# A change to a kernel

A Trainium2 kernel in raw Bass. Each change is traced through the code before it is run; then its result is given, and at the end why.

## The inputs

From the reference program:

~~~python
D_MODEL = 1024
BATCH = 1
SEQ = 512
DEPTH = 1
MEM_LEN = 256
HEAD_DIM = 64
ATTN_WIDTH = D_MODEL // 2
N_Q_HEADS = ATTN_WIDTH // HEAD_DIM
N_KV_HEADS = N_Q_HEADS // 4
Q_PER_KV = N_Q_HEADS // N_KV_HEADS
WINDOW = 128
BLOCK = 128
CONV_CH = D_MODEL // 4
CONV_WIDTH = 31
MEM_WIDTH = D_MODEL // 4
N_MEM_HEADS = MEM_WIDTH // HEAD_DIM
MIX_WIDTH = ATTN_WIDTH + CONV_CH + MEM_WIDTH
ROPE_THETA = 500000.0
ROPE_DIM = HEAD_DIM // 4
D_FF = 256 * math.ceil(8 * D_MODEL / 3 / 256)
EPS = 1e-6
Q_COLS = N_Q_HEADS * HEAD_DIM
KV_COLS = N_KV_HEADS * HEAD_DIM
GLU_COLS = 2 * CONV_CH
MQ_COLS = N_MEM_HEADS * HEAD_DIM
IN_COLS = Q_COLS + 2 * KV_COLS + GLU_COLS + MQ_COLS
SPLITS = [Q_COLS, Q_COLS + KV_COLS, Q_COLS + 2 * KV_COLS, Q_COLS + 2 * KV_COLS + GLU_COLS]
DEPTH_2 = 2
N_MIXERS = 2
N_HEADS = 16
N_KV_HEADS_2 = 4
GROUP = N_HEADS // N_KV_HEADS_2
IDX_HEADS = 8
IDX_DIM = 64
TOPK_MAX = 256
Q_BLOCK = 128
ROPE_THETA_2 = 10000.0
CONV_WIDTH_2 = 3
NORM_EPS = 1e-6
def setup_inputs(seed=0):
    out = dict(first_inputs(seed))
    for name, value in second_inputs(seed + 1).items():
        if name != "x":
            out[name + "_2"] = value
    return out
def setup_inputs(seed=0):
    import zlib
    import numpy as np
    out = dict(_drawn_inputs(seed))
    spreads = {}
    factors = {'g_q': 7.972,
     'g_k': 7.877,
     'sinks': 64.0,
     'b_dw': 3.859,
     'g_conv_ln': 2.918,
     'b_conv_ln': 8.0,
     'g_mem': 8.0,
     'g_mq': 8.0,
     'g_mk': 8.0,
     'norm1_g_2': 4.602,
     'norm2_g_2': 7.299,
     'attn_q_norm_g_2': 8.0,
     'attn_k_norm_g_2': 8.0,
     'idx_k_ln_g_2': 8.0,
     'idx_k_ln_b_2': 8.0}
    for name, (base, spread) in spreads.items():
        noise = np.random.default_rng([zlib.crc32(name.encode()), seed]).standard_normal(out[name].shape)
        drawn = base * np.exp(spread * noise) if base else spread * noise
        out[name] = __import__('jax').numpy.asarray(drawn.astype(out[name].dtype))
    for name, factor in factors.items():
        out[name] = (out[name] * factor).astype(out[name].dtype)
    return out
~~~

## The kernel

This version passes the check below. Parts that the changes do not touch are left out, as marked.

~~~python
from contextlib import ExitStack
import math
import numpy as np
import concourse.bass as bass
from concourse import mybir
ALU = mybir.AluOpType
ACT = mybir.ActivationFunctionType
F32 = mybir.dt.float32
F32R = mybir.dt.float32r
BF16 = mybir.dt.bfloat16
I32 = mybir.dt.int32
AX_X = mybir.AxisListType.X
P = 128
T = 512
D = 1024
KC = D // P
# ... lines 17 to 19 left out
TT = T // P
# ... lines 21 to 23 left out
RING = 4
LEAD = 3
WT = KC * P
DOWN_CUTS = (0, 6, 12, 17, 22)
UP_JOBS = 2 * FC
DOWN_JOBS = 4 * KC
# ... lines 30 to 49 stand in the diff
PAD_A = CONV_A - 1
PAD_B = CONV_B - 1
# ... lines 52 to 60 left out
PI_B = float(np.float32(np.round((TWO_PI - PI_A) * 2 ** 21) / 2 ** 21))
PI_C = float(np.float32(TWO_PI - PI_A - PI_B))
# ... lines 63 to 80 left out
    def at(self, key):
        assert self.keys[self.given] == key, (key, self.keys[self.given])
        self.given += 1
        return self.sem
def build(nc, A, out):
    ctx = ExitStack()
    with ctx:
# ... lines 88 to 136 left out
        ones = keep("ones", P)
        cols = keep("cols", NCOLS)
        modc = keep("modc", 2 * 6 * KC)
# ... lines 140 to 155 left out
        c_over = over[:, :, KC - 1, :]
        c_apart = ada_raw[:, 2 * T:4 * T].rearrange("p (s t) -> p s t", s=2)
        c_room = nc.dram_tensor("c_room", (P, 2 * T), F32).ap().rearrange("p (s t) -> p s t", s=2)
        ada_tile = (ada_raw[:, 0:2 * T].rearrange("p (s t) -> p s t", s=2), over[:, :, KC - 2, :], over[:, :, KC - 3, :])
        tab_one, tab_two, tab_sin, tab_cos = (ada_raw[:, n * T:(n + 1) * T] for n in range(4))
        def bank(n):
            return ps[:, n * T:(n + 1) * T]
        def chunk(t, k, width=T):
            return t[:, k * width:(k + 1) * width]
        def col(name, n=0, count=1):
            at = COLS[name][0] + n
            return cols[:, at:at + count]
# ... lines 168 to 174 left out
        TILES_A = ["g0", "a0", "kA", "g1", "a1", "vA", "qA0", "qA1", "qA2", "qA3", "mq0", "mq1",
                   "mk0", "mk1", "mv0", "mv1"]
        TILES_B = ["ki", "wi", "qi0", "qi1", "qi2", "qi3", "vB0", "vB1", "kB0", "kB1"] + [f"qB{t}" for t in range(8)]
        first_job, at = {}, 0
        for stage, count in (("ffn0", UP_JOBS + DOWN_JOBS), ("mixA", len(TILES_A)), ("outA", KC),
                             ("ffn1", UP_JOBS + DOWN_JOBS), ("mixB", len(TILES_B)), ("outB", KC),
                             ("ffn2", UP_JOBS + DOWN_JOBS), ("mixC", 3 * KC), ("outC", KC),
                             ("ffn3", UP_JOBS + DOWN_JOBS)):
# ... lines 183 to 217 left out
        ada_done = sem("ada_done")
# ... lines 219 to 243 left out
        RAW = {n: first_job[stage] for n, stage in enumerate(("ffn0", "mixA", "ffn1", "mixB", "ffn2", "mixC", "ffn3"))}
        RAW_PAIRS = {n: 2 if n == 0 else 1 for n in RAW}
# ... lines 246 to 253 stand in the diff
            same = [q for q in range(r) if ADA_SLOTS[q] == ADA_SLOTS[r]]
            return same[-1] if same else None
        def raw_halves(n):
            return (raw2_hi, raw2_lo) if n == 4 else (h_hi, h_lo)
        def shift_of(n):
            return modc[:, 3 * (n - 3) * KC:(3 * (n - 3) + 1) * KC]
        def shift_sum(n, s):
            return tmp[:, 3 * T + s * P:3 * T + s * P + (8 if n == 3 and s == 1 else P)]
# ... lines 262 to 271 left out
        HEADS = [t for t in TILES_A + TILES_B if has_norm(t) or has_rope(t)]
# ... lines 273 to 275 left out
        def step_of_rope(t):
            if t == "ki":
                return 6
            at = (TILES_A if t in TILES_A else TILES_B).index(t)
            return at + 4 if t[0] == "k" else at + 2
# ... lines 281 to 287 stand in the diff
        sq_read = Marks(sem("sq_read"), SQUARES)
        h_scaled = Marks(sem("h_scaled"), SCALED)
# ... lines 290 to 297 left out
        h_roped = Marks(sem("h_roped"), ROPES)
# ... lines 299 to 323 left out
        evac = Marks(sem("evac"), [t for t in TILES_A + TILES_B if is_token_major(t) or t == "ki" or t[0] == "g"])
# ... lines 325 to 406 left out
        TOP_EARLY = sum(before + between for before, between in TOPS_AT.values())
        TAPS_AT = {2: 3, 3: 3, 4: 6, 5: 6, 6: 5, 7: 6, 8: 3, 9: 5, 10: 5, 11: 4, 12: 3}
        LATE_TAPS = 2 * CONV_A - sum(TAPS_AT.values())
# ... lines 410 to 416 left out
        TAB = ["ang", "turns", "whole", "r1p", "r1", "r2p", "r2", "r3p", "r3", "clamp"]
        d_conv = Marks(sem("d_conv"), [(t, c) for c in range(2) for t in range(CONV_A)])
# ... lines 419 to 426 stand in the diff
                        ("tabB", "sin"), ("tabB", "abs"), ("tabB", "cos"), "stdB"])
        shift_acc = Marks(sem("shift_acc"), [(n, q, k) for n in SHIFTED for q in range(2) for k in range(KC)])
        g_misc = Marks(sem("g_misc"), [("tabA", s) for s in ["pos"] + TAB] + ["mem_sq", "mem_sum4", "mem_sum2", "mem_sum"] +
                       [("tabB", s) for s in ["pos"] + TAB])
        p_misc = Marks(sem("p_misc"), ["mem_total", "mem_spread", "conv_total", "conv_var", "conv_spread", "shift3", "ki_total", "shift4", "shift5", "shift6"])
# ... lines 432 to 446 left out
        def after(eng, marks, key):
            eng.wait_ge(marks.sem, marks.value[key])
# ... lines 449 to 469 left out
        def half_of(n, name):
            slot = {"A11": 0, "A12": 0, "S3": 1, "S2": 2, "S4": 2, "S1": 3, "A22": 3}[name]
            at = ((first_job[f"ffn{n}"] + slot) % RING) * WT
            return at + (HW if name in ("A12", "S4", "A22") else 0)
        def raw_half(n, u, which):
            slot = (unit_job(n, u) + which // 2) % RING
# ... lines 476 to 511 left out
        def _(sp):
            def load(first, i, step, src):
                slot, width = first % RING, src.shape[-1]
                sp.wait_ge(w_lo_done, i * step + (first + 1))
                sp.dma_start(w_raw[:, slot * WT:slot * WT + width], src).then_inc(w_in[slot], 16)
# ... lines 517 to 550 left out
            def swap_halves(t):
# ... lines 552 to 564 left out
                for head in range(0, P, HD):
                    for to, of in ((head, head + half), (head + half, head)):
                        sp.dma_start(turned(t)[to:to + half, :], straight(t)[of:of + half, :]).then_inc(rot_sem(t)[0], 16)
# ... lines 568 to 593 left out
        def _(pool):
            def c_again(stage):
                pool.wait_ge(c_stored, 16)
                pool.wait_ge(ada_done, ADA_FIRST[stage])
                pool.dma_start(c_row(stage), c_room).then_inc(c_in, 16)
            def ada_load(r):
                slot = ADA_SLOTS[r]
                if ada_before(r) is not None:
                    pool.wait_ge(ada_done, ada_before(r) + 1)
                pool.dma_start(ada_tile[slot], A["ada_w"][r].rearrange("p (s t) -> p s t", s=2)).then_inc(ada_in[slot], 16)
            def ada_rows(n):
                stage = f"ffn{n}"
                pool.wait_ge(job_done, first_job[stage] + UP_JOBS + RING)
                if n == 0:
                    pool.dma_start(c_over, A["c_row"].rearrange("p (s t) -> p s t", s=2)).then_inc(c_in, 16)
                else:
                    c_again(stage)
                placed = False
                for r in range(ADA_FIRST[stage], ADA_FIRST[stage] + ADA_COUNT[stage]):
# ... lines 613 to 615 left out
                            after(pool, a_misc, (("tabA", "tabB")[n], "cos"))
                    ada_load(r)
# ... lines 618 to 628 stand in the diff
                pool.wait_ge(w_hi_done, first + 1)
                pool.wait_ge(w_lo_done, first + RING)
                for half in range(2):
                    at = slot * WT + half * WT // 2
                    low = pool.tensor_tensor(w_lo[:, at:at + WT // 2], w_raw[:, at:at + WT // 2],
                                             f32(w_hi[:, at:at + WT // 2]), ALU.subtract)
                low.then_inc(w_lo_done, 1)
            def tables(which, positions, freq, turn):
                pool.wait_ge(hid_done, (turn - 1) * FC + 12)
                if turn == 2:
                    after(pool, h_roped, "qA3")
                    pool.wait_ge(ada_done, ADA_FIRST["ffn1"])
# ... lines 641 to 652 left out
                pool.tensor_scalar(tab_two, tab_one, 1.0 / TWO_PI, ROUNDER, ALU.mult, ALU.add).then_inc(did("turns"), 1)
# ... lines 654 to 662 left out
            tables("tabA", "positions", col("freq_a"), 1)
            ada_rows(0)
            for j in range(LEAD):
                split(first_job["mixA"] + j)
# ... lines 667 to 671 left out
            def halve_memory(part, done, before):
                after(pool, g_misc, before)
# ... lines 674 to 683 stand in the diff
                    pool.tensor_tensor(qA[:, :], memx[:, :], memx[:, :], ALU.mult).then_inc(g_misc.at("mem_sq"), 1)
                    halve_memory(4, "mem_sum4", "mem_sq")
# ... lines 686 to 688 left out
                if j == 11:
                    after(pool, a_misc, "mem_hi")
# ... lines 691 to 698 stand in the diff
                        after(pool, g_kept, group)
                        to, _ = group_places(True, group)
                        high, _ = group_places(False, group)
                        kept = kept_turned(group).rearrange("p (k t) -> p k t", k=2)
                        pool.tensor_tensor(to, kept, f32(high), ALU.subtract).then_inc(g_low.at(group), 1)
# ... lines 704 to 720 stand in the diff
                    after(pool, i_sum, (1, 5))
                if j == 11:
                    after(pool, i_sum, (2, 1))
# ... lines 724 to 734 stand in the diff
                for n, ((s_hi, s_lo), (m_hi, m_lo)) in enumerate(pairs):
                    if ready:
# ... lines 737 to 739 left out
                    mm = pe.matmul(dest, s_lo, m_hi, start=False, stop=last and n == len(pairs) - 1)
# ... lines 741 to 748 left out
            def norm_total(n):
                pe.wait_ge(ss_done, (KC + 1) * (n + 1))
                for b in range(TT):
                    mm = pe.matmul(bank(6)[:, b:b + 1], ssum[:, b * P:(b + 1) * P], ones[:, 0:1], start=True, stop=True)
                mm.then_inc(total_done, 1)
            def idle(count):
                for _ in range(count):
                    pe.matmul(bank(7)[:, 0:P], ones[:, :], ones[:, :], start=True, stop=True)
            def norm_spread(n):
                if n == 0:
                    pe.wait_ge(identity_in, 16)
                pe.wait_ge(rstd_done, n + 1)
                for b in range(TT):
# ... lines 762 to 776 stand in the diff
                    for k in range(KC):
                        pe.wait_ge(raw_lo_done, n * KC + k + 1)
# ... lines 779 to 784 left out
                        if k < KC - 1 and last:
                            mm.then_inc(raw_read, 1)
                        if (pair, k) == TOTAL_AT.get(n):
# ... lines 788 to 793 stand in the diff
                hid_hi, hid_lo, _, t_hi, t_lo, _, _ = places(n)
                def up(i, first=False, normed_first=None):
# ... lines 796 to 1017 left out
            def pair_score(pair, q_of, k_of, ident, mask):
# ... lines 1019 to 1021 left out
                to = scores_of(pair, n)
# ... lines 1023 to 1047 left out
            def pair_values(pair, pT, width, values_of):
# ... lines 1049 to 1054 left out
                for half in range(2):
                    at = (2 * (X % 2) + half) * width
                    slot = 2 * (X % 2) + half
# ... lines 1058 to 1080 left out
            def betweenA(m, part):
# ... lines 1082 to 1087 left out
                if part == 0 and m == 6:
# ... lines 1089 to 1092 left out
                    mm.then_inc(p_misc.at("mem_total"), 1)
                if part == 1 and m == 7:
# ... lines 1095 to 1099 left out
                    mm.then_inc(p_misc.at("mem_spread"), 1)
# ... lines 1101 to 1103 left out
            def sumsA(u):
                if u == LATE_TAPS + 2:
# ... lines 1106 to 1108 left out
                    mm.then_inc(p_misc.at("conv_total"), 1)
                if u == LATE_TAPS + 9:
# ... lines 1111 to 1113 left out
                    mm.then_inc(p_misc.at("conv_var"), 1)
                if u == len(PAIRS_A) + 2:
# ... lines 1116 to 1121 left out
                    mm.then_inc(p_misc.at("conv_spread"), 1)
# ... lines 1123 to 1171 left out
            def betweenB(m, part):
# ... lines 1173 to 1176 left out
                if part == 0 and m == 3:
                    after(pe, evac, "ki")
                    pe.matmul(bank(6), matsB[:, P:2 * P], kraw[:, :], start=True, stop=True)\
                        .then_inc(p_misc.at("ki_total"), 1)
# ... lines 1181 to 1191 left out
                tile_job(TILES_B, "mixB", m, 3, betweenB)
# ... lines 1193 to 1234 left out
        def _(act):
            def split(first, i, step, width=WT):
                slot = first % RING
                cut = slice(slot * WT, slot * WT + width)
                act.wait_ge(w_in[slot], i * (16 * step // RING) + 16 * (first // RING + 1))
                act.wait_ge(job_done, i * step + (first + 1))
                act.activation(w_hi[:, cut], w_raw[:, cut], ACT.Copy).then_inc(w_hi_done, 1)
# ... lines 1242 to 1283 left out
            def ffn(n, shift, next_gain=None):
# ... lines 1285 to 1346 left out
                def second_high_of(u, i, which):
                    act.wait_ge(w_sum_done, i * 8 + (4 * nth_unit(n, u) + W_SUM[("S4", "S1")[which]]))
                    act.wait_ge(job_done, i * 4 + (unit_job(n, u - 1) + 1 + which + RING))
                    at, slot = half_of(n, ("S2", "S1")[which]), (unit_job(n, u) + which) % RING
                    act.activation(w_hi[:, at:at + WT], w_raw[:, slot * WT:(slot + 1) * WT], ACT.Copy).then_inc(w_hi_done, 1)
# ... lines 1352 to 1388 left out
                def early_down(s):
                    job, m = J + UP_JOBS + s, nth_unit(n, FC - 1)
                    slot = job % RING
                    act.wait_ge(w_in[slot], 16 * (job // RING + 1))
# ... lines 1393 to 1420 left out
                def down(i, last, by_parts=False, first=False, ends=False):
                    for s in range(8):
# ... lines 1423 to 1426 left out
                        if first and s == 3 and n == 0:
                            act.wait_ge(c_in, 16)
                            act.activation(c_over, c_over, ACT.Silu).then_inc(c_ready, 1)
# ... lines 1430 to 1499 left out
            def query_std(which, count):
                mine = [QUERIES[which == "B"].index(t) for t in TURNED_SQUARES if t[1] == which]
                first, last = 2 * TT * mine[0], 2 * TT * (mine[-1] + 1)
# ... lines 1503 to 1533 left out
            def group_high(group):
                after(act, o_turned, group)
                to, of = group_places(False, group)
                act.activation(to, of, ACT.Copy).then_inc(g_hi.at(group), 1)
# ... lines 1538 to 1556 left out
            act.activation(sink8[:, :], col("sinks", 0, 8), ACT.Copy).then_inc(a_misc.at("sink8"), 1)
# ... lines 1558 to 1687 left out
            ffn(2, modc[:, 3 * KC:4 * KC], geff[:, 2 * KC:3 * KC])
            norm(5, modc[:, 6 * KC:7 * KC])
            J = first_job["mixC"]
            for i in range(2):
                for q in range(12):
# ... lines 1693 to 1695 left out
                    if (i, q) == (0, 0):
                        after(act, d_misc, "c_scaled")
# ... lines 1698 to 1700 left out
                        act.wait_ge(z_done, i * 4 + (l + 1))
                        act.activation(chunk(c_sb, l % 2), bank(q % 4), ACT.Copy).then_inc(c_done, 1)
# ... lines 1703 to 1708 stand in the diff
        @block.vector
        def _(dve):
            def split(first, i=0, step=4, width=WT):
                slot = first % RING
                cut = slice(slot * WT, slot * WT + width)
                dve.wait_ge(w_hi_done, i * step + (first + 1))
                dve.tensor_tensor(w_lo[:, cut], w_raw[:, cut], f32(w_hi[:, cut]), ALU.subtract).then_inc(w_lo_done, 1)
            def lead(first, i=0, step=4):
                if first + LEAD < JOBS or step > 4:
                    split(first + LEAD, i, step)
            def sum_x(r, j, parity):
                dve.wait_ge(sq_done, j + (8 * r + 1))
                dve.wait_ge(ss_done, j + ((KC + 1) * r + 1))
                dve.tensor_tensor(ssum[:, :], ssum[:, :], chunk(tmp, parity), ALU.add).then_inc(ss_done, 1)
# ... lines 1723 to 1736 left out
            def shift_through(n, q):
                job, acc = RAW[n] + q, shift_sum(n, q)
                width, at = acc.shape[-1], (job % RING) * WT
                dve.wait_ge(w_hi_done, job + 1)
                for k in range(KC):
                    w = w_raw[:, at + k * width:at + (k + 1) * width]
                    if k == 0:
                        dve.tensor_scalar(acc, w, shift_of(n)[:, 0:1], None, ALU.mult).then_inc(shift_acc.at((n, q, k)), 1)
                    else:
                        after(dve, shift_acc, (n, q, k - 1))
                        dve.scalar_tensor_tensor(acc, w, shift_of(n)[:, k:k + 1], acc, ALU.mult, ALU.add)\
                            .then_inc(shift_acc.at((n, q, k)), 1)
            def norm(n, gain, shift):
# ... lines 1750 to 1767 left out
                for k in range(KC + 1):
# ... lines 1769 to 1777 left out
                    if k:
                        dve.wait_ge(h_hi_done, KC * n + k)
                        dve.scalar_tensor_tensor(chunk(h_lo, k - 1), fresh(n, k - 1, ring), shift[:, k - 1:k],
                                                 f32(chunk(h_hi, k - 1)), ALU.add, ALU.subtract)\
# ... lines 1782 to 1785 left out
                if n in SHIFTED:
                    after(dve, p_misc, f"shift{n}")
                    for s in range(2):
                        width = shift_sum(n, s).shape[-1]
                        copied = dve.tensor_copy(shift_out(n, s)[0:width, :],
                                                 bank(7)[0:width, 8 + 2 * (n - 3) + s:9 + 2 * (n - 3) + s])
                    copied.then_inc(d_misc.at(f"shift{n}"), 1)
                if n % 2 == 0 and n // 2 in SEVEN:
                    dve.tensor_tensor(shift_gap[:, :], shift[:, 0:KC // 2], shift[:, KC // 2:KC], ALU.subtract)\
# ... lines 1795 to 1801 stand in the diff
                at = ADA_FIRST[stage] + r
                slot = ADA_SLOTS[at]
                dve.wait_ge(ada_in[slot], 16 * (ada_used(at) + 1))
                if stage == "ffn0":
# ... lines 1806 to 1813 stand in the diff
                hid_hi, hid_lo, hid_whole, t_hi, t_lo, t_sum, h_whole = places(n)
                def hidden_low(i, u):
# ... lines 1816 to 1819 left out
                def up(i, first=False):
                    for s in range(4):
# ... lines 1822 to 1835 left out
                        elif raw:
# ... lines 1837 to 1844 left out
                            else:
                                after(dve, d_misc, f"shift{2 * n}")
                                dve.scalar_tensor_tensor(chunk(tmp, 2 + u), chunk(tmp, 2 + u), shift_out(2 * n, 1),
                                                         chunk(tmp, u), ALU.add, ALU.mult).then_inc(hid_done, 1)
# ... lines 1849 to 1856 left out
                def t_sums(k):
# ... lines 1858 to 1863 left out
                    dve.scalar_tensor_tensor(t_room(t_sum, k, 2), near[:, high], shift_gap[:, k:k + 1], far[:, high],
                                             ALU.add, ALU.subtract).then_inc(t_sum_done, 1)
                    dve.wait_ge(t_sum_done, first + 1)
                    dve.scalar_tensor_tensor(t_room(t_sum, k, 1), far[:, high], up_shift, t_room(t_sum, k, 0),
                                             ALU.add, ALU.subtract).then_inc(t_sum_done, 1)
                    dve.wait_ge(t_sum_done, first + 3)
                    dve.scalar_tensor_tensor(t_room(t_sum, k, 3), far[:, low], up_shift, t_room(t_sum, k, 1),
                                             ALU.add, ALU.subtract).then_inc(t_sum_done, 1)
# ... lines 1872 to 1875 left out
                def third_sum(u, i):
# ... lines 1877 to 1880 left out
                    dve.tensor_tensor(sum_room(n), raw_half(n, u, 0), raw_half(n, u, 2), ALU.add).then_inc(w_sum_done, 1)
                def first_sum(u, i):
                    dve.wait_ge(w_sum_done, i * 8 + (4 * nth_unit(n, u) + W_SUM["S3"]))
                    dve.tensor_tensor(raw_half(n, u, 2), raw_half(n, u, 2), raw_half(n, u, 3), ALU.add).then_inc(w_sum_done, 1)
                def second_sum(u, i):
                    dve.wait_ge(first_lo_done, i * 2 + (nth_unit(n, u) + 1))
                    dve.wait_ge(w_sum_done, i * 8 + (4 * nth_unit(n, u) + W_SUM["S1"]))
                    dve.tensor_tensor(raw_half(n, u, 0), raw_half(n, u, 0), raw_half(n, u, 2), ALU.add).then_inc(w_sum_done, 1)
                def fourth_sum(u, i):
                    dve.wait_ge(w_sum_done, i * 8 + (4 * nth_unit(n, u) + W_SUM["S2"]))
                    dve.tensor_tensor(raw_half(n, u, 1), raw_half(n, u, 1), raw_half(n, u, 0), ALU.add).then_inc(w_sum_done, 1)
                def first_low_of(u, i):
                    at, slot = half_of(n, "A11"), unit_job(n, u) % RING
# ... lines 1894 to 1901 left out
                def second_low_of(u, i, which):
                    at, slot = half_of(n, ("S2", "S1")[which]), (unit_job(n, u) + which) % RING
# ... lines 1904 to 1913 left out
                def raw_both():
# ... lines 1915 to 1918 left out
                    else:
                        after(dve, d_misc, f"shift{2 * n}")
                        dve.scalar_tensor_tensor(chunk(hid_whole, 0), chunk(tmp, 2), shift_out(2 * n, 1), chunk(tmp, 0),
                                                 ALU.add, ALU.mult).then_inc(hid_done, 1)
# ... lines 1923 to 1929 left out
                def unit(i, e, last=False):
# ... lines 1931 to 1945 left out
                    dve.tensor_tensor(unit_bank(u, "e"), kept_part(u, "S3"), kept_part(u, "S1"), ALU.add).then_inc(up_sum_done, 1)
# ... lines 1947 to 1952 left out
                    dve.tensor_tensor(both, both, gate_banks(u), ALU.add).then_inc(gate_sum_done, 1)
# ... lines 1954 to 1964 left out
                def units():
# ... lines 1966 to 1995 left out
                    unit(UNITS // 2 - 1, 1, last=True)
                def down(i, last, by_parts=False, rows=(0,) * 8):
                    for s in range(8):
                        for r in range(sum(rows[:s]), sum(rows[:s + 1])):
                            ada_row(f"ffn{n}", sum(map(sum, ADA_AT[f"ffn{n}"][:i])) + r)
                        if last and s == 6:
                            if n == 0:
                                gains(0, "n1_0", 1)
# ... lines 2004 to 2014 stand in the diff
                                whole_low(u)
# ... lines 2016 to 2020 left out
                        if s % 4 == 3 and not by_parts:
                            t = s // 4
                            update_x(2 * n + 1, i * 2 + t, 4 + t, gates, J + UP_JOBS + s, i, 8)
                            if n < 3:
# ... lines 2025 to 2031 stand in the diff
                else:
# ... lines 2033 to 2039 left out
                if n < 3:
                    clear_sum(2 * n + 1)
                    for i in range(KC // 2):
                        down(i, i == KC // 2 - 1, by_parts=i == 0 and n in SEVEN, rows=ADA_AT[f"ffn{n}"][i])
# ... lines 2044 to 2048 left out
            def project(stage, r, gates, next_gain):
                J = first_job[stage]
                clear_sum(r)
                for i in range(KC // 4):
                    for s in range(4):
                        if stage == "outC" or i * 4 + s + LEAD >= KC:
                            if i * 4 + s + LEAD == KC:
                                dve.wait_ge(w_lo_done, J + KC + RING)
                            if r >= 4 and i * 4 + s + LEAD in (KC, KC + 1):
# ... lines 2058 to 2071 stand in the diff
                lead(J + 3, KC // 4 - 1)
            def ones_beside(v, count):
# ... lines 2074 to 2081 left out
            def head_norm(t, dest):
                W = M if t[:2] == "mk" else T
                after(dve, h_spread, t)
                if t == "ki":
                    dve.scalar_tensor_tensor(dest, dest, col("ln_g"), bank(5), ALU.mult, ALU.mult)\
                        .then_inc(d_misc.at("ki_g"), 1)
                    after(dve, d_misc, "ki_g")
                    dve.tensor_scalar(dest, dest, col("ln_b"), None, ALU.add).then_inc(h_normed.at(t), 1)
# ... lines 2090 to 2092 left out
            def head_rope(t, rop, dest):
# ... lines 2094 to 2100 left out
                dve.tensor_tensor(dest, chunk(rop, 0), chunk(rop, 1), ALU.add).then_inc(h_roped.at(t), 1)
# ... lines 2102 to 2110 left out
            def pair_max(pair, qns):
                n, q = keys_of(pair), query_column(pair)
                top_, shift = small2(0, pair), small2(1, pair)
# ... lines 2114 to 2124 left out
                if pair[0] != "win":
                    dve.tensor_tensor(shift, top_, qns[:, q:q + 2], ALU.mult).then_inc(u_negmax.at(pair), 1)
# ... lines 2127 to 2132 left out
                dve.scalar_tensor_tensor(shift, sink, -1.0, top_, ALU.mult, ALU.min).then_inc(u_negmax.at(pair), 1)
# ... lines 2134 to 2136 left out
            def keep_turned(pair, pT, width):
                X = PAIRS.index(pair)
# ... lines 2139 to 2159 left out
            def group_low(group):
                after(dve, g_hi, group)
                to, of = group_places(True, group)
                high, _ = group_places(False, group)
                dve.tensor_tensor(to, of, f32(high), ALU.subtract).then_inc(g_lo.at(group), 1)
# ... lines 2165 to 2173 left out
            dve.memset(ones[:, :], 1.0).then_inc(job_done, RING)
# ... lines 2175 to 2205 left out
            def conv_tap(t, c):
                src = glu[:, c * (PAD_A + T) + t:c * (PAD_A + T) + t + T]
                w = col("w_dw", c * CONV_A + t)
                if t == 0:
                    after(dve, glu_done, f"a{c}")
                    dve.tensor_scalar(bank(2 + c), src, w, col("b_dw", c), ALU.mult, ALU.add).then_inc(d_conv.at((t, c)), 1)
                else:
                    after(dve, d_conv, (t - 1, c))
                    dve.scalar_tensor_tensor(chunk(conv, c) if t >= LEAVES_BANK[c] else bank(2 + c), src, w,
                                             chunk(conv, c) if t > LEAVES_BANK[c] else bank(2 + c),
                                             ALU.mult, ALU.add).then_inc(d_conv.at((t, c)), 1)
# ... lines 2217 to 2259 left out
            def conv_part(u):
                if 1 <= u <= LATE_TAPS:
                    conv_tap(CONV_A - LATE_TAPS - 1 + u, 1)
                if u in (LATE_TAPS + 4, LATE_TAPS + 5):
                    after(dve, p_misc, "conv_total")
                    for c in [u - LATE_TAPS - 4]:
                        dve.scalar_tensor_tensor(chunk(conv, c), bank(5), -1.0 / (2 * P), chunk(conv, c), ALU.mult,
                                                 ALU.add).then_inc(d_misc.at(f"ctr{c}"), 1)
                if u == LATE_TAPS + 7:
                    after(dve, a_misc, "conv_sq1")
                    dve.tensor_tensor(chunk(hsA, 0), chunk(hsA, 0), chunk(hsA, 1), ALU.add).then_inc(d_misc.at("conv_sqs"), 1)
                if u == 26:
                    after(dve, a_misc, "conv_std")
                    dve.reciprocal(hrA[:, 64 + 32:64 + 32 + TT], hrA[:, 32:32 + TT]).then_inc(d_misc.at("conv_rstd"), 1)
# ... lines 2274 to 2290 left out
            dve.tensor_tensor(kraw[:, :], bank(0), ssum[:, :], ALU.mult).then_inc(d_misc.at("ki_scaled"), 1)
            dve.tensor_tensor(relu[0:8, 0:T], bank(1)[0:8, :], ssum[0:8, :], ALU.mult).then_inc(d_misc.at("wi_scaled"), 1)
            def index_sum(b, h):
# ... lines 2294 to 2301 left out
                else:
                    after(dve, i_sum, (b, h - 1))
                    dve.scalar_tensor_tensor(s, r, w, s, ALU.mult, ALU.add).then_inc(i_sum.at((b, h)), 1)
# ... lines 2305 to 2320 left out
            ones_beside(vB, 4 * TT).then_inc(d_misc.at("onesB"), 1)
            narrow("B", matsB, ident16B, mask16B)
            done = 0
            for m in range(2, len(TILES_B) + 1):
                if m == 2:
                    after(dve, p_misc, "ki_total")
                    dve.scalar_tensor_tensor(kraw[:, :], bank(6), -1.0 / HD, kraw[:, :], ALU.mult, ALU.add)\
                        .then_inc(d_misc.at("ki_ctr"), 1)
# ... lines 2329 to 2347 left out
            def topB(u):
                if u == 1:
                    head_rope("qB7", ropB, chunk(qB, 7))
                at = TOP_EARLY + sum(n for v, n in TOPS_IN_PAIRS.items() if v < u)
                for b, r in ROUND_LIST[at:at + TOPS_IN_PAIRS.get(u, 0)]:
                    take_top(b, r)
            query_inverse("B", 8 * len(QUERIES[1]), qscB, qnsB)
            attention(PAIRS_B, qnsB, pTB, T, osbB, topB)
            after(dve, d_misc, "geff1")
            project("outB", 4, modc[:, 2 * KC:3 * KC], geff[:, KC:2 * KC])
            ffn(2, geff[:, KC:2 * KC], modc[:, 3 * KC:4 * KC], modc[:, 5 * KC:6 * KC], geff[:, 2 * KC:3 * KC])
            norm(5, geff[:, 2 * KC:3 * KC], modc[:, 6 * KC:7 * KC])
            for l in range(2):
                dve.memset(zc[:, l * (PAD_B + T):l * (PAD_B + T) + PAD_B], 0.0)
            J = first_job["mixC"]
            for i in range(2):
# ... lines 2364 to 2369 stand in the diff
                        dve.tensor_tensor(zc[:, PAD_B:PAD_B + T], bank(1), ssum[:, :], ALU.mult)\
                            .then_inc(d_misc.at("z_scaled"), 1)
# ... lines 2372 to 2374 left out
                    if role == 1:
# ... lines 2376 to 2379 left out
                        if (i, q) == (0, 1):
                            after(dve, d_misc, "z_scaled")
                            dve.scalar_tensor_tensor(z, z, shift_out(5, 1), chunk(c_sb, 0), ALU.add, ALU.mult).then_inc(z_done, 1)
# ... lines 2383 to 2385 left out
                        for t in range(CONV_B):
# ... lines 2387 to 2391 left out
                            else:
                                dve.wait_ge(tap_done, i * 12 + (3 * l + t + 4))
                                dve.scalar_tensor_tensor(y, z, w, y, ALU.mult, ALU.add).then_inc(tap_done, 1)
# ... lines 2395 to 2431 left out
def layout(v):
# ... lines 2433 to 2465 left out
    w = np.concatenate([ug[:, :P], ua[:, :P], k, ug[:, P:], ua[:, P:], vv, q, mq, g["w_mem_kv"][0]], axis=1)
    a["w_mix"] = tiles(w)
    w = g["w_out"][0]
    a["w_out"] = tiles(np.concatenate([heads_apart(w[:512], 0, order), w[512:]], axis=0))
    w = g["attn_w_in_2"][0]
    q, k, vv, qi, ki, wi = np.split(w, [1024, 1280, 1536, 2048, 2112], axis=1)
    order = [h for pair in range(2) for r in range(4) for h in (8 * pair + r, 8 * pair + 4 + r)]
    q = heads_apart(q, 1, order)
    main = tiles(np.concatenate([ki, ki, qi, vv, k, q], axis=1))
    wt = np.zeros((1, P, WT), np.float32)
    wt[:, :, :KC * 8] = tiles(wi, 8)
    a["w_mix_b"] = np.concatenate([main[0:1], wt, main[1:]], axis=0)
    a["w_out_b"] = tiles(heads_apart(g["attn_w_out_2"][0], 0, order))
    b_gate, c_gate, uu = (tiles(t) for t in np.split(g["conv_w_in_2"][0], 3, axis=1))
# ... lines 2480 to 2486 stand in the diff
    import concourse.bacc as bacc
    from concourse.bass_utils import run_bass_kernel_spmd
    arrays = layout(inputs)
    nc = bacc.Bacc("TRN2", target_bir_lowering=False, num_devices=1)
    aps = {n: nc.dram_tensor(f"in_{n}", a.shape, mybir.dt.from_np(a.dtype), kind="ExternalInput").ap()
# ... lines 2492 to 2496 left out
    return np.ascontiguousarray(got.reshape(D, T).T).reshape(1, T, D)
~~~

## The check

Each version is built for the chip and then run in the instruction-level simulator with its race detector on. The run must end, and the outputs must be finite and agree with the reference within bounds. A version can fail by a data race, a semaphore race, a deadlock, NaN or inf, wrong values, a read of memory that it has not written, or a refusal by the build. The simulator fills memory that was never written with NaN and refuses most reads of bytes that still belong to an earlier tile.

## Change 1, to the kernel above

~~~diff
--- before.py
+++ after.py
@@ -30,20 +30,20 @@
 ADA_ROWS = 2 * 6 * KC
 ADA_AT = {
     "ffn0": ((0, 0, 0, 0, 1, 1, 1, 1), (1, 2, 1, 1, 2, 1, 2, 1), (1, 2, 1, 1, 2, 1, 2, 1), (1, 1, 1, 1, 0, 0, 0, 0)),
-    "outA": ((1, 1, 1, 1, 1, 1, 1, 1),),
-    "ffn1": ((0, 0, 0, 0, 1, 1, 1, 1), (1, 1, 1, 1, 1, 1, 1, 1), (1, 1, 1, 1, 1, 1, 1, 1), (1, 1, 0, 0, 0, 0, 0, 0)),
-    "outB": ((1, 1, 1, 1, 1, 0, 0, 0),),
+    "ffn1": ((0, 0, 0, 0, 1, 1, 1, 1), (1, 1, 1, 1, 1, 2, 1, 1), (1, 1, 1, 1, 1, 2, 1, 1), (1, 1, 0, 0, 0, 0, 0, 0)),
     "ffn2": ((0, 0, 0, 0, 1, 1, 1, 1), (1, 2, 1, 1, 1, 2, 1, 1), (1, 2, 1, 1, 1, 2, 1, 1), (1, 1, 0, 0, 0, 0, 0, 0)),
-    "outC": ((1, 1, 1, 1, 1, 0, 0, 0),),
+    "mixC": ((1, 0, 1) * 5 + (1, 1, 1, 1, 0, 1, 1, 0, 0),),
 }
 ADA_STAGES = list(ADA_AT)
 ADA_COUNT = {stage: sum(map(sum, at)) for stage, at in ADA_AT.items()}
 ADA_FIRST = {stage: sum(ADA_COUNT[t] for t in ADA_STAGES[:n]) for n, stage in enumerate(ADA_STAGES)}
 def ada_slots(stage):
-    if stage[:3] == "out":
+    if stage == "mixC":
         return (0,) * ADA_COUNT[stage]
     late = sum(ADA_AT[stage][3])
     return ((1, 2, 0) * 32)[:ADA_COUNT[stage] - late] + (1, 0, 1, 0)[:late]
+ADA_GROUPS = (0, 1, 4, 7, 2, 3, 5, 6, 8, 10, 9, 11)
+ADA_ORDER = [g * KC + k for g in ADA_GROUPS for k in range(KC)]
 ADA_SLOTS = sum((ada_slots(stage) for stage in ADA_STAGES), ())
 CONV_A = 31
 CONV_B = 3
@@ -246,8 +246,9 @@
         TOTAL_AT = {n: (0, 1) if n else (0, KC - 2) for n in RAW}
         SPREAD_AT = {n: (0, 2) if n else (1, 0) for n in RAW}
         SHIFTED = range(3, 7)
+        LEADS = (1, 2)
         def c_row(stage):
-            return c_apart if stage[:3] == "out" else c_over
+            return c_apart if stage == "mixC" else c_over
         def ada_used(r):
             return ADA_SLOTS[:r].count(ADA_SLOTS[r])
         def ada_before(r):
@@ -281,7 +282,6 @@
         def ropes_at(tiles, m):
             due = [t for t in tiles if has_rope(t) and step_of_rope(t) == m]
             return sorted(due, key=lambda t: t[0] != "k")
-        ROPES_A = [t for m in range(len(TILES_A) + 4) for t in ropes_at(TILES_A, m)]
         ROPES = [t for tiles in (TILES_A, TILES_B) for m in range(len(tiles) + 4) for t in ropes_at(tiles, m)]
         RINGED = [t for t in HEADS if has_rope(t) and t[0] == "q"]
         h_sq = Marks(sem("h_sq"), SQUARES)
@@ -419,8 +419,8 @@
         d_misc = Marks(sem("d_misc"),
                        ["geff0", "g0_scaled", "a0_scaled", "onesA", "ident16A", "mask16A", "mem_rstd"] +
                        [("mem", k) for k in range(KC)] +
-                       ["qinvA", "qscA", "qnsA", "ctr0", "ctr1", "conv_sqs", "conv_rstd", "conv_n0", "conv_n1", "geff1", "shift3", "ki_scaled", "wi_scaled", "onesB", "ident16B", "mask16B", "ki_ctr", "ki_g",
-                        "qinvB", "qscB", "qnsB", "geff2", "shift4", "geff3", "shift5", "c_scaled", "z_scaled", "shift6"])
+                       ["qinvA", "qscA", "qnsA", "ctr0", "ctr1", "conv_sqs", "conv_rstd", "conv_n0", "conv_n1", "geff1", "geff2", "shift3", "ki_scaled", "wi_scaled", "onesB", "ident16B", "mask16B", "ki_ctr", "ki_g",
+                        "qinvB", "qscB", "qnsB", "shift4", "geff3", "shift5", "c_scaled", "z_scaled", "shift6"])
         a_misc = Marks(sem("a_misc"),
                        ["sink8", ("tabA", "sin"), ("tabA", "abs"), ("tabA", "cos"), "mem_std", "mem_hi", "stdA",
                         "conv_sq0", "conv_sq1", "conv_std", "conv_y0", "conv_y1",
@@ -618,11 +618,6 @@
                     if n == 0 and r == 2:
                         pool.wait_ge(c_ready, 1)
                         pool.dma_start(c_room, c_over).then_inc(c_stored, 16)
-            def ada_beside(stage, tile):
-                if tile == 0:
-                    c_again(stage)
-                if tile < ADA_COUNT[stage]:
-                    ada_load(ADA_FIRST[stage] + tile)
             pool.wait_ge(raw_lo_done, KC)
             def split(first):
                 slot = first % RING
@@ -674,10 +669,6 @@
                 pool.tensor_tensor(qA[:, 0:part * M], qA[:, 0:part * M], qA[:, part * M:2 * part * M], ALU.add)\
                     .then_inc(g_misc.at(done), 1)
             for j in range(LEAD, len(TILES_A) + KC):
-                if j == len(TILES_A):
-                    after(pool, h_roped, ROPES_A[-1])
-                if j - len(TILES_A) - LEAD + 1 >= 0:
-                    ada_beside("outA", j - len(TILES_A) - LEAD + 1)
                 split(first_job["mixA"] + j)
                 if j == 5:
                     pool.wait_ge(stage_in, 32)
@@ -691,8 +682,6 @@
                     for k in range(4):
                         low = pool.tensor_tensor(chunk(mh_lo, k), chunk(memx, k), f32(chunk(mh_hi, k)), ALU.subtract)
                     low.then_inc(mem_low, 1)
-            for tile in range(KC - LEAD + 1, KC):
-                ada_beside("outA", tile)
             def turned_lows():
                 for group in GROUPS:
                     if low_by_pool(group):
@@ -704,17 +693,11 @@
             after(pool, h_roped, "qA3")
             tables("tabB", "positions_2", col("freq_b"), 2)
             ada_rows(1)
-            for j in range(LEAD):
-                split(first_job["mixB"] + j)
             pool.wait_ge(x_done, 32)
             pool.dma_start(matsB[:, :], A["mats"]).then_inc(stage_in, 16)
             for j in range(LEAD, len(TILES_B) + KC):
                 if j == len(TILES_B) + LEAD:
-                    after(pool, h_roped, "qB7")
-                    ada_beside("outB", 0)
                     turned_lows()
-                if j - len(TILES_B) - LEAD + 1 > 0:
-                    ada_beside("outB", j - len(TILES_B) - LEAD + 1)
                 if j == 9:
                     after(pool, h_roped, "qi3")
                 if j == 10:
@@ -724,11 +707,11 @@
                 if 15 <= j <= 20:
                     after(pool, h_roped, f"qB{j - 15}")
                 split(first_job["mixB"] + j)
-            for tile in range(KC - LEAD + 1, KC):
-                ada_beside("outB", tile)
+            after(pool, h_roped, "qB7")
             ada_rows(2)
-            for tile in range(KC):
-                ada_beside("outC", tile)
+            c_again("mixC")
+            for r in range(ADA_COUNT["mixC"]):
+                ada_load(ADA_FIRST["mixC"] + r)
         @block.tensor
         def _(pe):
             def product(ready, dest, pairs, first, last):
@@ -762,15 +745,15 @@
                     mm = pe.matmul(bank(6)[:, b * P:(b + 1) * P], token_rstd[:, b:b + 1].to_broadcast([P, P]), identity[:, :],
                                    start=True, stop=True)
                 mm.then_inc(spread_done, 1)
+            def shift_total(n):
+                after(pe, shift_acc, (n, 1, KC - 1))
+                for s in range(2):
+                    acc = shift_sum(n, s)
+                    mm = pe.matmul(bank(7)[0:acc.shape[-1], 8 + 2 * (n - 3) + s:9 + 2 * (n - 3) + s], acc, ones[:, 0:1],
+                                   start=True, stop=True)
+                mm.then_inc(p_misc.at(f"shift{n}"), 1)
             def first_two(js, n, pairs=1):
                 hi, lo = raw_halves(n)
-                if n in SHIFTED:
-                    after(pe, shift_acc, (n, 1, KC - 1))
-                    for s in range(2):
-                        acc = shift_sum(n, s)
-                        mm = pe.matmul(bank(7)[0:acc.shape[-1], 8 + 2 * (n - 3) + s:9 + 2 * (n - 3) + s], acc, ones[:, 0:1],
-                                       start=True, stop=True)
-                    mm.then_inc(p_misc.at(f"shift{n}"), 1)
                 for pair in range(pairs):
                     last = pair == pairs - 1
                     take(js + 2 * pair + 1)
@@ -788,6 +771,8 @@
                             norm_total(n)
                         if (pair, k) == SPREAD_AT.get(n):
                             norm_spread(n)
+                        if n in SHIFTED and (pair, k) == (0, KC - 2):
+                            shift_total(n)
             def ffn(n):
                 J = first_job[f"ffn{n}"]
                 N = 2 * n
@@ -1703,6 +1688,7 @@
                     if role == 2:
                         act.wait_ge(y_done, i * 4 + (l + 3))
                         act.activation(y_hi[:, bass.ds(i * (4 * T) + l * T, T)], chunk(tap, l % 2), ACT.Copy).then_inc(y_hi_done, 1)
+            act.wait_ge(ada_done, ADA_ROWS)
             after(act, d_misc, "geff3")
             project("outC", 6, geff[:, 3 * KC:4 * KC])
             ffn(3, modc[:, 9 * KC:10 * KC])
@@ -1795,7 +1781,7 @@
                         .then_inc(shift_gap_done, 1)
                     dve.wait_ge(shift_gap_done, SEVEN.index(n // 2) + 1)
             def gains(n, g, scale_at):
-                dve.wait_ge(ada_done, (scale_at + 1) * KC)
+                dve.wait_ge(ada_done, (ADA_GROUPS.index(scale_at) + 1) * KC)
                 dve.scalar_tensor_tensor(geff[:, n * KC:(n + 1) * KC], modc[:, scale_at * KC:(scale_at + 1) * KC], 1.0,
                                          col(g, 0, KC), ALU.add, ALU.mult).then_inc(d_misc.at(f"geff{n}"), 1)
             def ada_row(stage, r):
@@ -1806,8 +1792,9 @@
                     dve.wait_ge(c_ready, 1)
                 else:
                     dve.wait_ge(c_in, 16 * (ADA_STAGES.index(stage) + 1))
-                dve.tensor_tensor_reduce(ada_tile[slot], ada_tile[slot], c_row(stage), 1.0, col("ada_b", at), ALU.mult, ALU.add,
-                                         modc[:, at:at + 1]).then_inc(ada_done, 1)
+                to = ADA_ORDER[at]
+                dve.tensor_tensor_reduce(ada_tile[slot], ada_tile[slot], c_row(stage), 1.0, col("ada_b", to), ALU.mult, ALU.add,
+                                         modc[:, to:to + 1]).then_inc(ada_done, 1)
             def ffn(n, gain, shift, gates, next_gain=None):
                 norm(2 * n, gain, shift)
                 J = first_job[f"ffn{n}"]
@@ -2004,11 +1991,12 @@
                                 dve.wait_ge(c_stored, 16)
                             elif n == 1:
                                 gains(1, "n2_0", 4)
+                                gains(2, "n1_1", 7)
                             elif n == 2:
                                 gains(3, "n2_1", 10)
                         if last and n in (1, 2) and 8 - LEAD <= s < 10 - LEAD:
                             shift_through(2 * n + 1, s - (8 - LEAD))
-                        if not (last and (n != 2 and s >= 8 - LEAD or s == 7)):
+                        if not (last and (n not in LEADS and s >= 8 - LEAD or s == 7)):
                             split(J + UP_JOBS + s + LEAD, i, 8, down_width(s, by_parts, last))
                         if by_parts and s < 4:
                             for u in range(6 + 4 * s, 10 + 4 * s):
@@ -2025,7 +2013,7 @@
                                 sum_x(2 * n + 1, i * 2 + t, t)
                             if next_gain is not None:
                                 raw_low(2 * n + 1, i * 2 + t, next_gain)
-                        if last and n == 2 and s == 7:
+                        if last and n in LEADS and s == 7:
                             split(J + UP_JOBS + s + LEAD, i, 8)
                 if n in SEVEN:
                     units()
@@ -2058,14 +2046,10 @@
                                 shift_through(r, i * 4 + s + LEAD - KC)
                             if i * 4 + s < KC - 1:
                                 lead(J + s, i)
-                        for q in range(ADA_AT[stage][0][i * 4 + s]):
-                            ada_row(stage, sum(ADA_AT[stage][0][:i * 4 + s]) + q)
-                        if stage == "outB" and i * 4 + s == 6:
-                            gains(2, "n1_1", 7)
                         if stage == "outB" and i * 4 + s == 0:
-                            dve.wait_ge(ada_done, 3 * KC)
+                            dve.wait_ge(ada_done, 5 * KC)
                         if stage == "outC" and i * 4 + s == 0:
-                            dve.wait_ge(ada_done, 9 * KC)
+                            dve.wait_ge(ada_done, ADA_ROWS)
                         update_x(r, i * 4 + s, s, gates, J + s, i, 4)
                         sum_x(r, i * 4 + s, s % 2)
                         raw_low(r, i * 4 + s, next_gain)
@@ -2364,6 +2348,9 @@
                 for q in range(12):
                     if i or q:
                         lead(J + q, i, 12)
+                    tile = 12 * i + q
+                    for r in range(sum(ADA_AT["mixC"][0][:tile]), sum(ADA_AT["mixC"][0][:tile + 1])):
+                        ada_row("mixC", r)
                     if (i, q) == (0, 0):
                         dve.wait_ge(job_done, J + 2 + RING)
                         dve.tensor_tensor(chunk(c_sb, 0), bank(0), ssum[:, :], ALU.mult).then_inc(d_misc.at("c_scaled"), 1)
@@ -2480,7 +2467,7 @@
     a["w_mix_c"] = np.ascontiguousarray(np.stack([c_gate, uu, b_gate], axis=1)).reshape(3 * KC, P, WT)
     a["w_out_c"] = tiles(g["conv_w_out_2"][0])
     ada = [np.asarray(g["ada_w_2"][l]).T for l in range(2)]
-    a["ada_w"] = np.ascontiguousarray(np.concatenate(ada, axis=0)).reshape(ADA_ROWS, P, D)
+    a["ada_w"] = np.ascontiguousarray(np.concatenate(ada, axis=0).reshape(ADA_ROWS, P, D)[ADA_ORDER])
     a["c_row"] = np.ascontiguousarray(np.broadcast_to(g["c_2"].reshape(1, D), (P, D)))
     return a
 def kernel(**inputs):
~~~

### Trace

1. Hunks in order.
- ADA_AT: "outA/outB/outC" go, "mixC" comes with 24 entries, and ffn1 grows. ADA_GROUPS and ADA_ORDER are new.
- LEADS; c_row keyed on "mixC" (c_apart); ROPES_A deleted.
- d_misc: "geff2" moves next to "geff1".
- Pool: ada_beside, the mixB lead splits and the qB7/ROPES_A waits are removed; a qB7 wait and the mixC loads are added.
- PE: shift_total moves to k = KC-2 of first_two (bank 7, p_misc).
- ACT: waits ada_done ADA_ROWS before outC.
- DVE: gains threshold, ada_row target column, geff2 in ffn1, mixB lead splits, project waits, rows in mixC.
- layout: ada_w permuted.

2. Counts. ffn0 is 4+11+11+4 = 30. ffn1 is 4+9+9+2 = 24. ffn2 is 4+10+10+2 = 26. mixC is 10+6 = 16 over 15+9 = 24 tiles. The total is 96 = ADA_ROWS. Firsts are 0, 30, 54, 80. The DVE loop `tile = 12 * i + q` runs 0..23: tile 0 takes row 0, tile 1 none, tile 2 row 1, and tile 21 row 15. All rows are consumed.

3. Permutation. Row `at` of ada_w now holds natural row ADA_ORDER[at]. DVE uses `to = ADA_ORDER[at]` for both `col("ada_b", to)` and `modc[:, to:to + 1]`. ADA_GROUPS names each of 0..11 once, so every modc column is written once. The weights, bias and destination agree.

4. Is each modc group finished before it is read? Positions: groups 0,1,4,7,2,3 are rows 0..47, group 5 is 48..55, group 6 is 56..63, group 8 is 64..71, group 10 is 72..79, group 9 is 80..87 and group 11 is 88..95.
- gains(0) waits 16, gains(1) 24, gains(2) 32, gains(3) 80. At the ffn1 call 54 rows have been issued, and at the ffn2 call 80, since the last down puts its rows at s = 0, 1 and gains at s = 6. All can be met.
- outB's gates are group 2: `wait_ge(ada_done, 5 * KC)` = 40, exact.
- outC's gates are group 8, and its shift_through reads group 9: the wait for 96 covers both, as well as ffn3's groups 9 and 11.

5. Shift group 3 (rows 40..47) is read by norm(4) and shift_through(4), and no explicit wait for 48 is printed on DVE. Is it ordered? Row 47 is index 17 of ffn1, slot 0. Row 50, index 20, is the next in slot 0, and Pool waits `ada_before(r) + 1` = 48 before loading it. DVE waits on that ada_in before row 50, so from then on DVE has seen 48. ACT gets the same through geff1, which DVE increments later.

6. ffn2's gates (group 5, rows 48..55) straddle a stage: rows 54 and 55 run in ffn2 itself, at down i = 0, s = 4 and 5. update_x takes the gates per tile in `not by_parts` trips two tiles at a time, so tiles 6 and 7 belong to i = 3. The body of update_x is left out, so a per-tile gate column is its natural reading. For tiles 0 and 1, row 53 (slot 0) was loaded after ada_done 51, so rows 48 and 49 are seen. For the later ones, `c_again("ffn2")` waits 54 and DVE waits c_in before row 54; rows 54 and 55 are seen through the loads of rows 57 and 58. The order holds.

7. Group 6 (rows 56..63) feeds shift_through(5) at ffn2's last trip. Row 63 is followed in its slot by row 66, loaded after 64, well before i = 3, where 78 rows already precede. ACT's norm(5) follows DVE signals of the same norm.

8. c_in. c_again adds 16 per stage: ffn0 16, ffn1 32, ffn2 48, mixC 64. DVE waits `16 * (index + 1)`, which gives the same four values. Slot counters use global ADA_SLOTS on both sides.

9. ada_raw reuse. tab_sin and tab_cos are ada_raw[2T:4T], the same bytes as c_apart. The only write to c_apart now is `c_again("mixC")`, after `after(pool, h_roped, "qB7")`, the last rope of B by TILES_B order. tables turn 2 waits ada_done 30 and h_roped qA3. qA3 (step 9+2 = 11) is also the last rope of A, so deleting ROPES_A loses nothing there. Slot 0 in mixC is a single buffer: Pool loads row r+1 after ada_done r+1, and DVE reads row r after ada_in. No cycle: Pool has nothing else to do there, and the DMA needs only DVE's previous row.

10. ffn1 late slots: rows of i = 3 are indices 22 and 23, slots 1 and 0. The last slot 2 use is index 19, at i = 2, s = 5, clear of the last trip.

11. mixB lead splits move to DVE. With n = 1, i = 3, s = 5 the job is J+UP_JOBS+8 + 24 = first_job["mixB"]; s = 6 gives +1; s = 7 is skipped by the condition and done after update_x as +2. Three jobs, each once. Pool resumes at mixB+3 with `wait_ge(w_lo_done, first + RING)`, met only after DVE's third increment, so increments by two engines stay ordered. Could Pool's `wait_ge(x_done, 32)` block DVE? DVE's next weight lows do not need Pool before that point. shift_through reads w_raw before the split that releases the slot, in the same queue. down_width and ACT's high of mixB+2 are in left-out lines; n = 2 already takes this path.

12. d_misc order. DVE issues geff1 then geff2 at s = 6, then shift3 in norm(3); the list reads "geff1", "geff2", "shift3". geff3 still comes in ffn2, between shift4 and shift5. The `at` assertion holds.

13. shift_total after k = 6. DVE waits p_misc shift{n} in norm after its k loop. PE, up to k = 6, needs raw_lo_done up to KC-1 of that n, plus norm_total and norm_spread, whose waits precede that DVE wait; shift_acc is incremented before norm. Chunk 6's raw_read comes earlier in the loop body, so the h_hi chain advances. No cycle appears. Its start=True clears bits of bank 7 only; the Trainium skill states a first_mm clears the whole bank on written quadrants. norm_total and norm_spread are in bank 6, and the raw products printed for mixB and mixC sit in banks 0 and 1, so no open sum is cleared there. The product banks of ffn2 and ffn3 are left out, but shift columns placed before full-width products could not have survived in a shared bank.

14. turned_lows loses the qB7 wait ahead of it. It still waits g_kept per group. head_rope qB7 runs at u = 1 of attention; whether a group's low place overlaps rope buffers is in left-out lines.

15. ACT's `wait_ge(ada_done, ADA_ROWS)`: row 15 at tile 21 needs a DMA and DVE's progress, and ACT has finished its mixC loop by then. No cycle is visible.

16. Weighing: no fault follows from the printed lines. The riskiest new accesses are modc groups read under lower thresholds, closed by the ada_before waits and `5 * KC`, and the c_apart write, closed by the qB7 wait. The remaining doubt is unseen aliasing behind turned_lows and the ACT side of the ffn1 lead. The forecast is that it passes.

Verdict before the run: it passes the check (chance of passing: 77 in 100).

### Result

The version passed the check. It also gave the right result on a Trainium2 chip.

## Why change 1 passed

A near version deadlocked:

~~~text
DeadlockException: Deadlock detected!
simulate(): machine quiescent with 41 timeline(s) still parked — deadlock:
  core 0 I-10381: parked on SemWait { wait: SyncWait { sync_type: semaphore, id: 142, ant_name: Some("ada_done"), wait_mode: sem_ge_imm, wait_value: Some(96), wait_reg: None }, receive_overhead_ns: 4 }
  core 0 I-14057: parked on SemWait { wait: SyncWait { sync_type: semaphore, id: 114, ant_name: Some("w_hi_done"), wait_mode: sem_ge_imm, wait_value: Some(306), wait_reg: None }, receive_overhead_ns: 7 }
[cut]
~~~

From that version to this one:

~~~diff
--- before.py
+++ after.py
@@ -33,5 +33,5 @@
     "ffn1": ((0, 0, 0, 0, 1, 1, 1, 1), (1, 1, 1, 1, 1, 2, 1, 1), (1, 1, 1, 1, 1, 2, 1, 1), (1, 1, 0, 0, 0, 0, 0, 0)),
     "ffn2": ((0, 0, 0, 0, 1, 1, 1, 1), (1, 2, 1, 1, 1, 2, 1, 1), (1, 2, 1, 1, 1, 2, 1, 1), (1, 1, 0, 0, 0, 0, 0, 0)),
-    "mixC": ((1, 0, 1) * 5 + (1, 0, 1, 1, 0, 1, 1, 0, 0),),
+    "mixC": ((1, 0, 1) * 5 + (1, 1, 1, 1, 0, 1, 1, 0, 0),),
 }
 ADA_STAGES = list(ADA_AT)
~~~

The easiest break is the row count. Both `act.wait_ge(ada_done, ADA_ROWS)` and the outC wait in `project` ask for 96, but the rows issued come from `ADA_AT`, and nothing printed forces the two to agree. Here ffn0, ffn1, ffn2 and mixC give 30 + 24 + 26 + 16 = 96. The line that keeps it right is `"mixC": ((1, 0, 1) * 5 + (1, 1, 1, 1, 0, 1, 1, 0, 0),)`, 10 + 6 rows.

The near version had `(1, 0, 1, 1, 0, 1, 1, 0, 0)`, 5 in the tail: 95 rows. Pool loads and DVE reduces by the same counts, so `ada_done` stops at 95. I-10381, parked on `ada_done` 96, is likely ACT's new wait before outC.

I-14057 wants `w_hi_done` 306. With one increment per job and FC = 22, outC starts at job 302, so 306 is outC's fourth weight high. That is likely DVE's `lead(J + s, i)` at the first trip of `project`, which stands before DVE's own `ada_done` wait, while ACT, which makes that high, is stuck.

The rule comes from the code and the message: a `wait_ge` above the total of all increments never ends.

The trace in hindsight. The forecast was right. Step 2 decided it: "10+6 = 16 over 15+9 = 24 tiles", total 96, row 15 at tile 21; step 15 applied it to ACT's wait. On recount only step 8 is loose: ffn0's row is loaded by a plain `pool.dma_start`, not `c_again`, and there DVE waits `c_ready`, so `16 * (index + 1)` is DVE's wait in the three later stages only; the counts still agree.

Step 16 ranked the `modc` thresholds and the `c_apart` write as riskiest and did not name the 96 count, which the near version shows to be the fragile one.

Steps 6 (`update_x` body), 11 (ACT's high, `down_width`), 13 (product banks) and 14 (`turned_lows` overlap) rested on left-out lines. The passing run settles those doubts for the simulator, and the stated chip run gave the right result.

To carry over. When work is redistributed over a schedule table while waits use a separate total constant, sum the table by hand and compare it with the largest value waited for. One missing entry deadlocks every engine behind that wait.
